# A change to a kernel

A Trainium2 kernel in Tile. Each change is traced through the code before it is run; then its result is given, and at the end why.

## The inputs

From the reference program:

~~~python
D_MODEL = 1024
BATCH = 1
SEQ = 512
DEPTH = 1
ROPE_THETA = 500000.0
EPS = 1e-6
Q_BLOCK = 128
D_FF = 2816
MLA_HEADS = 8
MLA_Q_RANK = 256
MLA_KV_RANK = 128
MLA_NOPE = 64
MLA_ROPE = 32
MLA_V = 64
MLA_WIDTH = MLA_HEADS * MLA_V
DIFF_HEADS = 4
DIFF_HEAD_DIM = 64
DIFF_ROT = DIFF_HEAD_DIM // 4
DIFF_WIDTH = DIFF_HEADS * 2 * DIFF_HEAD_DIM
IN_SPLITS = (MLA_Q_RANK, MLA_KV_RANK, MLA_ROPE, DIFF_WIDTH, DIFF_WIDTH, DIFF_WIDTH, D_MODEL, D_MODEL)
IN_COLS = sum(IN_SPLITS)
kernel_name = "hybrid_mla_diffattn_gated_macaron"
_first_inputs = setup_inputs
_narrow_inputs = setup_inputs
~~~

The reference program's inputs, by name, type and shape:

~~~text
x: float32 [1, 512, 1024]
positions: int32 [1, 512]
ffn1_norm: float32 [1, 1024]
ffn1_w_gate: float32 [1, 1024, 2816]
ffn1_w_up: float32 [1, 1024, 2816]
ffn1_w_down: float32 [1, 2816, 1024]
mix_norm: float32 [1, 1024]
w_in: float32 [1, 1024, 4000]
mla_q_norm: float32 [1, 256]
mla_w_uq: float32 [1, 256, 768]
mla_kv_norm: float32 [1, 128]
mla_w_ukv: float32 [1, 128, 1024]
diff_lam_q1: float32 [1, 64]
diff_lam_k1: float32 [1, 64]
diff_lam_q2: float32 [1, 64]
diff_lam_k2: float32 [1, 64]
diff_subln: float32 [1, 128]
w_proj_mla: float32 [1, 512, 1024]
w_proj_diff: float32 [1, 512, 1024]
w_out: float32 [1, 1024, 1024]
ffn2_norm: float32 [1, 1024]
ffn2_w_gate: float32 [1, 1024, 2816]
ffn2_w_up: float32 [1, 1024, 2816]
ffn2_w_down: float32 [1, 2816, 1024]
final_norm: float32 [1024]
~~~

## The kernel

This version passes the check below.

~~~python
import math
from contextlib import ExitStack
import concourse.bass as bass
import concourse.tile as tile
from concourse import mybir
from concourse._compat import with_exitstack
F32 = mybir.dt.float32
F32R = mybir.dt.float32r
I32 = mybir.dt.int32
AF = mybir.ActivationFunctionType
ALU = mybir.AluOpType
AX = mybir.AxisListType
P = 128
T = 512
NB = T // P
DM = 1024
KT = DM // P
FF = 2816
FT = FF // P
EPS = 1e-6
NH = 8
NOPE = 64
ROPE = 32
VD = 64
DH = 4
HD = 64
ROT = 16
MLA_SCALE = (NOPE + ROPE) ** -0.5
DIFF_SCALE = HD ** -0.5
LAM_INIT = 0.8 - 0.6 * math.exp(-0.3 * 0)
TWO_PI = 2.0 * math.pi
C1 = 6.28125
C2 = TWO_PI - C1
PI_LO = 3.1415925
MAGIC = 12582912.0
RSQRT_MAGIC = float(0x5F3759DF)
BIG = 1e30
def as_f32(ap):
    return ap.bitcast(F32)
@with_exitstack
def hybrid_layer_kernel(ctx: ExitStack, tc: tile.TileContext, x, positions,
                        ffn1_norm, ffn1_w_gate, ffn1_w_up, ffn1_w_down, mix_norm, w_in,
                        mla_q_norm, mla_w_uq, mla_kv_norm, mla_w_ukv,
                        diff_lam_q1, diff_lam_k1, diff_lam_q2, diff_lam_k2, diff_subln,
                        w_proj_mla, w_proj_diff, w_out,
                        ffn2_norm, ffn2_w_gate, ffn2_w_up, ffn2_w_down, final_norm,
                        rope_const, out):
    nc = tc.nc
    vec, act, pool, pe = nc.vector, nc.scalar, nc.gpsimd, nc.tensor
    const = ctx.enter_context(tc.tile_pool(name="const", bufs=1))
    small = ctx.enter_context(tc.tile_pool(name="small", bufs=4))
    wraw = ctx.enter_context(tc.tile_pool(name="wraw", bufs=2))
    wspl = ctx.enter_context(tc.tile_pool(name="wspl", bufs=3))
    psum = ctx.enter_context(tc.tile_pool(name="psum", bufs=2, space=bass.MemoryType.PSUM))
    BANKS = dict(gb=3, sc=2, tp=2, pv=1)
    def bank(tag="gb"):
        return psum.tile([P, T], F32, name="bank_" + tag, tag=tag, bufs=BANKS[tag])
    ident = const.tile([P, P], F32, name="ident")
    pool.memset(ident, 1.0)
    pool.affine_select(out=ident, in_=ident, compare_op=ALU.is_equal, fill=0.0, base=0,
                       pattern=[[-1, P]], channel_multiplier=1)
    ones = const.tile([P, 1], F32, name="ones")
    pool.memset(ones, 1.0)
    cmask = const.tile([P, T], F32, name="cmask")
    pool.memset(cmask, 0.0)
    pool.affine_select(out=cmask[:, T - P:T], in_=cmask[:, T - P:T], compare_op=ALU.is_ge, fill=-BIG,
                       base=0, pattern=[[-1, P]], channel_multiplier=1)
    def load(view, eng=None):
        _, a, b = view.shape
        t = wraw.tile([P, a, b], F32, name="raw", tag="raw")
        (eng or nc.sync).dma_start(out=t, in_=view)
        return t
    def split(src, shape=None):
        shape = list(shape or src.shape)
        hi = wspl.tile(shape, F32R, name="whi", tag="whi")
        lo = wspl.tile(shape, F32R, name="wlo", tag="wlo")
        act.copy(hi, src)
        vec.tensor_tensor(out=lo, in0=src, in1=as_f32(hi), op=ALU.subtract)
        return hi, lo
    def kview(w, c0, c1):
        return w[0].rearrange("(a p) n -> p a n", p=P)[:, :, c0:c1]
    def mm3(ps, wh, wl, xh, xl, start, stop):
        pe.matmul(ps, wl, xh, start=start, stop=False)
        pe.matmul(ps, wh, xh, start=False, stop=False)
        pe.matmul(ps, wh, xl, start=False, stop=stop)
    def gemm(ps, whl, sel, xs):
        wh, wl = whl
        n = len(xs)
        for k, (xh, xl) in enumerate(xs):
            mm3(ps, sel(wh, k), sel(wl, k), xh, xl, k == 0, k == n - 1)
    def kcols(w, k):
        return w[:, k, :]
    GROWS = 28
    grow = const.tile([GROWS, P], F32, name="grow")
    r0 = 0
    gcol = {}
    for name, ap, n in (("ffn1", ffn1_norm, 8), ("mix", mix_norm, 8), ("ffn2", ffn2_norm, 8),
                        ("q", mla_q_norm, 2), ("kv", mla_kv_norm, 1), ("sub", diff_subln, 1)):
        act.dma_start(out=grow[r0:r0 + n, :], in_=ap.rearrange("o (a p) -> (o a) p", p=P))
        gcol[name] = r0
        r0 += n
    def rsqrt_cols(ssq, inv_n, n, name):
        v = small.tile([P, n], F32, name="rs_v")
        vec.tensor_scalar(out=v, in0=ssq, scalar1=inv_n, scalar2=EPS, op0=ALU.mult, op1=ALU.add)
        i = small.tile([P, n], I32, name="rs_i")
        vec.tensor_scalar(out=i, in0=v.bitcast(I32), scalar1=1, scalar2=None, op0=ALU.logical_shift_right)
        y = small.tile([P, n], F32, name=name, tag="rs_y")
        vec.tensor_scalar(out=y.bitcast(I32), in0=i, scalar1=-1.0, scalar2=RSQRT_MAGIC,
                          op0=ALU.mult, op1=ALU.add)
        h = small.tile([P, n], F32, name="rs_h")
        vec.tensor_scalar(out=h, in0=v, scalar1=-0.5, scalar2=None, op0=ALU.mult)
        for _ in range(3):
            t = small.tile([P, n], F32, name="rs_t")
            vec.tensor_tensor(out=t, in0=y, in1=y, op=ALU.mult)
            vec.tensor_tensor(out=t, in0=t, in1=h, op=ALU.mult)
            vec.scalar_tensor_tensor(out=y, in0=t, scalar=1.5, in1=y, op0=ALU.add, op1=ALU.mult)
        return y
    def bcast_cols(r):
        ps = bank("sc")
        for tb in range(NB):
            pe.matmul(ps[:, tb * P:(tb + 1) * P], r[:, tb:tb + 1].broadcast_to([P, P]), ident,
                      start=True, stop=True)
        return ps
    def ssq_cols(sq):
        ps = bank("sc")
        for tb in range(NB):
            pe.matmul(ps[:, tb:tb + 1], sq[:, tb * P:(tb + 1) * P], ones, start=True, stop=True)
        return ps[:, 0:NB]
    Rb = const.tile([P, T], F32, name="Rb")
    dram = ctx.enter_context(tc.tile_pool(name="dram", bufs=1, space=bass.MemoryType.DRAM))
    x1d = dram.tile([KT, P, T], F32, name="x1d")
    xg_stack = ExitStack()
    xgp = xg_stack.enter_context(tc.tile_pool(name="xgp", bufs=KT))
    ffn1_stack = ExitStack()
    xpool = ffn1_stack.enter_context(tc.tile_pool(name="xpool", bufs=1))
    work = ffn1_stack.enter_context(tc.tile_pool(name="work", bufs=2))
    xt = [xpool.tile([P, T], F32, name=f"xt{k}") for k in range(KT)]
    def gain_split(src, gain):
        xh = xgp.tile([P, T], F32R, name="xh", tag="xh")
        xl = xgp.tile([P, T], F32R, name="xl", tag="xl")
        act.activation(xh, src, AF.Copy, scale=gain)
        vec.scalar_tensor_tensor(out=xl, in0=src, scalar=gain, in1=as_f32(xh), op0=ALU.mult, op1=ALU.subtract)
        return xh, xl
    def set_R(r):
        ps = bcast_cols(r)
        vec.tensor_copy(Rb, ps)
    tbl = ExitStack()
    tcs = tbl.enter_context(tc.tile_pool(name="tcs", bufs=1, side="right"))
    tbl_a = ExitStack()
    tqk = tbl_a.enter_context(tc.tile_pool(name="tqk", bufs=1, side="right"))
    with tc.tile_pool(name="xnat", bufs=1) as xnp:
        gc = const.tile([P, GROWS], F32, name="gc")
        xn = xnp.tile([P, NB, DM], F32, name="xn")
        for c in range(4):
            cs = slice(c * 256, (c + 1) * 256)
            nc.sync.dma_start(out=xn[:, :, cs], in_=x[0].rearrange("(b p) d -> p b d", p=P)[:, :, cs])
        gps = bank("pv")
        pe.transpose(gps[:, 0:GROWS], grow, ident[0:GROWS, 0:GROWS])
        vec.tensor_copy(gc, gps[:, 0:GROWS])
        def gain(name, k):
            c = gcol[name] + k
            return gc[:, c:c + 1]
        xg = []
        for k in range(KT):
            ps = bank(("sc", "tp")[k % 2])
            for tb in range(NB):
                pe.transpose(ps[:, tb * P:(tb + 1) * P], xn[:, tb, k * P:(k + 1) * P], ident)
            xg.append(gain_split(ps, gain("ffn1", k)))
            if k % 2:
                act.copy(xt[k], ps)
            else:
                vec.tensor_copy(xt[k], ps)
        ssq = small.tile([P, NB], F32, name="ssq0")
        for tb in range(NB):
            junk = xnp.tile([P, DM], F32, name="junk", tag="junk")
            act.activation(junk, xn[:, tb, :], AF.Square, accum_out=ssq[:, tb:tb + 1])
        set_R(rsqrt_cols(ssq, 1.0 / DM, NB, "r0"))
    def sumsq_add(work, acc, k, src):
        if k == 0:
            vec.tensor_tensor(out=acc, in0=src, in1=src, op=ALU.mult)
        else:
            sq = work.tile([P, T], F32, name="sq", tag="sq")
            act.activation(sq, src, AF.Square)
            vec.tensor_tensor(out=acc, in0=acc, in1=sq, op=ALU.add)
    def ffn_up(work, hp, w_gate, w_up, xg, extra=None):
        hs = []
        for f2 in range(FT // 2):
            if extra is not None:
                extra(f2)
            raw_g = load(kview(w_gate, f2 * 256, (f2 + 1) * 256))
            raw_u = load(kview(w_up, f2 * 256, (f2 + 1) * 256))
            for s in range(2):
                ps_g, ps_u = bank(), bank()
                gemm(ps_g, split(raw_g[:, :, s * P:(s + 1) * P]), kcols, xg)
                gemm(ps_u, split(raw_u[:, :, s * P:(s + 1) * P]), kcols, xg)
                g = work.tile([P, T], F32, name="g", tag="g")
                u = work.tile([P, T], F32, name="u", tag="u")
                vec.tensor_tensor(out=g, in0=ps_g, in1=Rb, op=ALU.mult)
                act.activation(g, g, AF.Silu)
                vec.tensor_tensor(out=u, in0=ps_u, in1=Rb, op=ALU.mult)
                vec.scalar_tensor_tensor(out=g, in0=g, scalar=0.5, in1=u, op0=ALU.mult, op1=ALU.mult)
                hh = hp.tile([P, T], F32R, name="hh", tag="hh")
                hl = hp.tile([P, T], F32R, name="hl", tag="hl")
                act.copy(hh, g)
                vec.tensor_tensor(out=hl, in0=g, in1=as_f32(hh), op=ALU.subtract)
                hs.append((hh, hl))
        return hs
    rc = const.tile([P, 20], F32, name="rc")
    act.dma_start(out=rc, in_=rope_const)
    tables = [(tqk if j < 3 else tcs).tile([P, T], F32, name=f"table{j}") for j in range(5)]
    t_even, t_odd, t_kr, t_cos, t_sin = tables
    def rope_table(f2):
        j = f2 - 2
        if not 0 <= j < 5:
            return
        c = rc[:, 4 * j:4 * j + 4]
        t = tables[j]
        pos = work.tile([P, T], I32, name="pos", tag="sq")
        act.dma_start(out=pos, in_=positions[0].partition_broadcast(P))
        a = work.tile([P, T], F32, name="ang", tag="g")
        kk = work.tile([P, T], F32, name="kk", tag="u")
        vec.tensor_copy(a, pos)
        vec.tensor_scalar(out=a, in0=a, scalar1=c[:, 0:1], scalar2=None, op0=ALU.mult)
        vec.tensor_scalar(out=kk, in0=a, scalar1=c[:, 1:2], scalar2=1.0 / TWO_PI, op0=ALU.add, op1=ALU.mult)
        vec.tensor_scalar(out=kk, in0=kk, scalar1=MAGIC, scalar2=None, op0=ALU.add)
        vec.tensor_scalar(out=kk, in0=kk, scalar1=MAGIC, scalar2=None, op0=ALU.subtract)
        vec.scalar_tensor_tensor(out=a, in0=kk, scalar=-C1, in1=a, op0=ALU.mult, op1=ALU.add)
        vec.scalar_tensor_tensor(out=a, in0=kk, scalar=-C2, in1=a, op0=ALU.mult, op1=ALU.add)
        vec.tensor_scalar(out=a, in0=a, scalar1=c[:, 1:2], scalar2=PI_LO, op0=ALU.add, op1=ALU.min)
        vec.tensor_scalar(out=a, in0=a, scalar1=-PI_LO, scalar2=None, op0=ALU.max)
        act.activation(t, a, AF.Sin)
        vec.tensor_scalar(out=t, in0=t, scalar1=c[:, 2:3], scalar2=c[:, 3:4], op0=ALU.mult, op1=ALU.add)
    with tc.tile_pool(name="h1", bufs=FT) as hp:
        hs = ffn_up(work, hp, ffn1_w_gate, ffn1_w_up, xg, rope_table)
        xg = []
        acc = work.tile([P, T], F32, name="acc", tag="u")
        wd = ffn1_w_down[0].rearrange("(a p) n -> p a n", p=P)
        for n2 in range(KT // 2):
            pss = [bank(), bank()]
            for f0, f1 in ((0, 8), (8, 16), (16, 22)):
                raw = load(wd[:, f0:f1, n2 * 256:(n2 + 1) * 256])
                for s in range(2):
                    wh, wl = split(raw[:, :, s * P:(s + 1) * P])
                    for f in range(f0, f1):
                        mm3(pss[s], wh[:, f - f0, :], wl[:, f - f0, :], hs[f][0], hs[f][1], f == 0, f == FT - 1)
            for s in range(2):
                k = n2 * 2 + s
                vec.tensor_tensor(out=xt[k], in0=xt[k], in1=pss[s], op=ALU.add)
                pool.dma_start(out=x1d[k], in_=xt[k])
                xg.append(gain_split(xt[k], gain("mix", k)))
                sumsq_add(work, acc, k, xt[k])
    r1 = rsqrt_cols(ssq_cols(acc), 1.0 / DM, NB, "r1")
    r1c = const.tile([P, NB], F32, name="r1c")
    vec.tensor_copy(r1c, r1)
    set_R(r1)
    ffn1_stack.close()
    off = dict(cq=0, ckv=256, kr=384, dq=416, dk=928, dv=1440, gm=1952, gd=2976)
    mix = ExitStack()
    ymp = mix.enter_context(tc.tile_pool(name="ymp", bufs=NH // 2))
    ep = mix.enter_context(tc.tile_pool(name="ep", bufs=3))
    zp = mix.enter_context(tc.tile_pool(name="zp", bufs=2))
    qad = dram.tile([DH, 4, 64, T], F32, name="qad")
    kad = dram.tile([DH, 4, 64, T], F32, name="kad")
    kld = dram.tile([DH, P, T], F32, name="kld")
    gd_ = {nm: dram.tile([KT, P, T], F32, name=f"{nm}_d") for nm in ("gm", "gd")}
    dvd = dram.tile([P, DH, NB, 2, P], F32, name="dvd")
    mla = ExitStack()
    ml = mla.enter_context(tc.tile_pool(name="ml", bufs=1))
    lat = ExitStack()
    lt = lat.enter_context(tc.tile_pool(name="lt", bufs=1))
    tmp_stack = ExitStack()
    tp = tmp_stack.enter_context(tc.tile_pool(name="tp", bufs=1))
    for t in (t_kr, t_cos, t_sin):
        vec.tensor_tensor(out=t, in0=t, in1=Rb, op=ALU.mult)
    lamv = tp.tile([P, 4, HD], F32, name="lamv")
    for j, ap in enumerate((diff_lam_q1, diff_lam_k1, diff_lam_q2, diff_lam_k2)):
        act.dma_start(out=lamv[:, j, :], in_=ap[0].partition_broadcast(P))
    nlam = const.tile([P, 1], F32, name="nlam")
    lsum = small.tile([P, 2], F32, name="lsum")
    for j in range(2):
        lj = small.tile([P, HD], F32, name="lj", bufs=1)
        vec.tensor_tensor(out=lj, in0=lamv[:, 2 * j, :], in1=lamv[:, 2 * j + 1, :], op=ALU.mult)
        vec.tensor_reduce(out=lsum[:, j:j + 1], in_=lj, axis=AX.X, op=ALU.add)
    act.activation(lsum, lsum, AF.Exp)
    vec.tensor_tensor(out=nlam, in0=lsum[:, 0:1], in1=lsum[:, 1:2], op=ALU.subtract)
    vec.tensor_scalar(out=nlam, in0=nlam, scalar1=-1.0, scalar2=-LAM_INIT, op0=ALU.mult, op1=ALU.add)
    rep = tp.tile([P, P], F32, name="rep")
    vec.tensor_copy(rep[:, 0:32], ident[:, 0:32])
    for j in range(1, 4):
        vec.tensor_tensor(out=rep[:, 0:32], in0=rep[:, 0:32], in1=ident[:, 32 * j:32 * j + 32], op=ALU.add)
    for j in range(1, 4):
        vec.tensor_copy(rep[:, 32 * j:32 * j + 32], rep[:, 0:32])
    def lat_norm(pss, gname, inv_n, name):
        hls = []
        sqa = ep.tile([P, T], F32, name="lsq", tag="e")
        for j, ps in enumerate(pss):
            z = ep.tile([P, T], F32, name="z", tag="e")
            vec.tensor_tensor(out=z, in0=ps, in1=Rb, op=ALU.mult)
            zh = lt.tile([P, T], F32R, name=f"{name}h{j}")
            zl = lt.tile([P, T], F32R, name=f"{name}l{j}")
            g = gain(gname, j)
            act.activation(zh, z, AF.Copy, scale=g)
            vec.scalar_tensor_tensor(out=zl, in0=z, scalar=g, in1=as_f32(zh), op0=ALU.mult, op1=ALU.subtract)
            hls.append((zh, zl))
            if j == 0:
                act.activation(sqa, z, AF.Square)
            else:
                act.activation(z, z, AF.Square)
                vec.tensor_tensor(out=sqa, in0=sqa, in1=z, op=ALU.add)
        return hls, rsqrt_cols(ssq_cols(sqa), inv_n, NB, f"r_{name}")
    raw = load(kview(w_in, 0, 256))
    ps_c = [bank(), bank()]
    for j in range(2):
        gemm(ps_c[j], split(raw[:, :, j * P:(j + 1) * P]), kcols, xg)
    cq, rq = lat_norm(ps_c, "q", 1.0 / 256, "cq")
    rq_ps = bcast_cols(rq)
    for t in (t_even, t_odd):
        vec.tensor_tensor(out=t, in0=t, in1=rq_ps, op=ALU.mult)
    raw = load(kview(w_in, 256, 416))
    ps_c = bank()
    gemm(ps_c, split(raw[:, :, 0:P]), kcols, xg)
    ckv, rkv = lat_norm([ps_c], "kv", 1.0 / 128, "ckv")
    ch, cl = ckv[0]
    rkvb = lt.tile([P, T], F32, name="rkvb")
    vec.tensor_copy(rkvb, bcast_cols(rkv))
    wkr = tp.tile([P, KT, P], F32R, name="wkr")
    for d, s0, s1 in ((0, 0, 32), (32, 16, 32), (48, 0, 16)):
        n = s1 - s0
        src = raw[:, :, P + s0:P + s1]
        act.copy(wkr[:, :, d:d + n], src)
        vec.tensor_tensor(out=wkr[:, :, 64 + d:64 + d + n], in0=src, in1=as_f32(wkr[:, :, d:d + n]),
                          op=ALU.subtract)
    ps_k = bank()
    for k in range(KT):
        pe.matmul(ps_k, wkr[:, k, :], xg[k][0], start=(k == 0), stop=False)
        pe.matmul(ps_k, wkr[:, k, :], xg[k][1], start=False, stop=(k == KT - 1))
    krt = tp.tile([P, T], F32, name="krt")
    vec.tensor_tensor(out=krt, in0=ps_k, in1=t_kr, op=ALU.mult)
    ps_kr = bank()
    pe.matmul(ps_kr, rep, krt, start=True, stop=True)
    kt_h = [ml.tile([P, T], F32R, name=f"kth{o}") for o in range(2)]
    kt_l = [ml.tile([P, T], F32R, name=f"ktl{o}") for o in range(2)]
    for o in range(2):
        rows = slice(64, 128) if o == 0 else slice(0, 64)
        act.copy(kt_h[o][rows, :], ps_kr[rows, :])
        vec.tensor_tensor(out=kt_l[o][rows, :], in0=ps_kr[rows, :], in1=as_f32(kt_h[o][rows, :]), op=ALU.subtract)
    pss = [bank(t) for t in ("gb", "gb", "gb", "pv")]
    dvv = w_in[0].rearrange("(a p) n -> p a n", p=P)[:, :, off["dv"]:off["dv"] + 512]
    for k4 in range(2):
        raw = load(dvv[:, 4 * k4:4 * k4 + 4, :])
        for k2 in range(2):
            wh, wl = split(raw[:, 2 * k2:2 * k2 + 2, :])
            for kk in range(2):
                k = 4 * k4 + 2 * k2 + kk
                for tb in range(NB):
                    ts = slice(tb * P, (tb + 1) * P)
                    xh, xl = xg[k][0][:, ts], xg[k][1][:, ts]
                    pe.matmul(pss[tb], xh, wl[:, kk, :], start=(k == 0), stop=False)
                    pe.matmul(pss[tb], xh, wh[:, kk, :], start=False, stop=False)
                    pe.matmul(pss[tb], xl, wh[:, kk, :], start=False, stop=(k == KT - 1))
    for tb in range(NB):
        vh = zp.tile([P, T], F32R, name="vh", tag="zh")
        vl = zp.tile([P, T], F32R, name="vl", tag="zl")
        act.activation(vh, pss[tb], AF.Copy, scale=r1c[:, tb:tb + 1])
        vec.scalar_tensor_tensor(out=vl, in0=pss[tb], scalar=r1c[:, tb:tb + 1], in1=as_f32(vh),
                                 op0=ALU.mult, op1=ALU.subtract)
        nc.sync.dma_start(out=dvd[:, :, tb, 0, :], in_=as_f32(vh).rearrange("p (h c) -> p h c", c=P))
        nc.sync.dma_start(out=dvd[:, :, tb, 1, :], in_=as_f32(vl).rearrange("p (h c) -> p h c", c=P))
    tmp_stack.close()
    up_stack = ExitStack()
    up = up_stack.enter_context(tc.tile_pool(name="up", bufs=1))
    rawq = wraw.tile([P, 2, NH, NOPE + ROPE], F32, name="rawq", tag="raw")
    nc.sync.dma_start(out=rawq, in_=mla_w_uq[0].rearrange("(a p) (h c) -> p a h c", p=P, c=NOPE + ROPE))
    uqh = up.tile([P, 2, NH, P], F32R, name="uqh")
    uql = up.tile([P, 2, NH, P], F32R, name="uql")
    even = ((0, 0, 96), (96, 80, 96), (112, 64, 80))
    odd = ((64, 0, 64), (32, 64, 96), (0, 80, 96), (16, 64, 80))
    for a in range(2):
        for o, cs in ((0, even), (1, odd)):
            for d, s0, s1 in cs:
                dh = uqh[:, a, o::2, d:d + s1 - s0]
                src = rawq[:, a, o::2, s0:s1]
                act.copy(dh, src)
                vec.tensor_tensor(out=uql[:, a, o::2, d:d + s1 - s0], in0=src, in1=as_f32(dh), op=ALU.subtract)
    qf = []
    for h in range(NH):
        ps = bank()
        for a in range(2):
            mm3(ps, uqh[:, a, h, :], uql[:, a, h, :], cq[a][0], cq[a][1], a == 0, a == 1)
        q = ml.tile([P, T], F32, name=f"qf{h}")
        vec.tensor_tensor(out=q, in0=ps, in1=(t_even, t_odd)[h % 2], op=ALU.mult)
        qf.append(q)
    up_stack.close()
    up = up_stack.enter_context(tc.tile_pool(name="up_kv", bufs=1))
    rawkv = wraw.tile([P, NH, P], F32, name="rawkv", tag="raw")
    nc.sync.dma_start(out=rawkv, in_=mla_w_ukv[0].rearrange("p (h c) -> p h c", c=P))
    kvh = up.tile([P, 2, NH, NOPE], F32R, name="kvh")
    kvl = up.tile([P, 2, NH, NOPE], F32R, name="kvl")
    src = rawkv.rearrange("p h (g c) -> p g h c", g=2)
    act.copy(kvh, src)
    vec.tensor_tensor(out=kvl, in0=src, in1=as_f32(kvh), op=ALU.subtract)
    kf = []
    for pr in range(NH // 2):
        ps = bank()
        sel = slice(2 * pr, 2 * pr + 2)
        mm3(ps, kvh[:, 0, sel, :].rearrange("p h c -> p (h c)"), kvl[:, 0, sel, :].rearrange("p h c -> p (h c)"),
            ch, cl, True, True)
        k = ml.tile([P, T], F32, name=f"kf{pr}")
        vec.tensor_tensor(out=k, in0=ps, in1=rkvb, op=ALU.mult)
        kf.append(k)
    vt = ml.tile([P, NB, NH // 2, 2, P], F32R, name="vt")
    for tb in range(NB):
        ps = bank()
        ts = slice(tb * P, (tb + 1) * P)
        pe.matmul(ps, ch[:, ts], kvl[:, 1], start=True, stop=False)
        pe.matmul(ps, ch[:, ts], kvh[:, 1], start=False, stop=False)
        pe.matmul(ps, cl[:, ts], kvh[:, 1], start=False, stop=True)
        pv = ps.rearrange("p (a o c) -> p a o c", o=2, c=VD)
        for o in range(2):
            hi = vt[:, tb, :, o, o * 64:o * 64 + 64]
            lo = vt[:, tb, :, o, 64 - o * 64:128 - o * 64]
            act.activation(hi, pv[:, :, o, :], AF.Copy, scale=rkv[:, tb:tb + 1])
            vec.scalar_tensor_tensor(out=lo, in0=pv[:, :, o, :], scalar=rkv[:, tb:tb + 1], in1=as_f32(hi),
                                     op0=ALU.mult, op1=ALU.subtract)
    up_stack.close()
    lat.close()
    tbl_a.close()
    def softmax_block(ps, i, scale, nmax, den):
        n = (i + 1) * P
        e = ep.tile([P, T], F32, name="e", tag="e")
        vec.tensor_tensor_reduce(out=ps[:, 0:n], in0=ps[:, 0:n], in1=cmask[:, T - n:T], op0=ALU.add, op1=ALU.min,
                                 scale=-scale, scalar=3e38, accum_out=nmax)
        act.activation(e[:, 0:n], ps[:, 0:n], AF.Exp, bias=nmax, scale=-1.0, accum_out=den)
        return e
    ptp = mla.enter_context(tc.tile_pool(name="ptp", bufs=2))
    ym = []
    for pr in range(NH // 2):
        for o in range(2):
            rows = slice(o * 64, o * 64 + 64)
            act.copy(kt_h[o][rows, :], kf[pr][rows, :])
            vec.tensor_tensor(out=kt_l[o][rows, :], in0=kf[pr][rows, :], in1=as_f32(kt_h[o][rows, :]),
                              op=ALU.subtract)
        yf = ptp.tile([P, T], F32, name="yf", tag="yf", bufs=1)
        for o in range(2):
            h = 2 * pr + o
            qh = ptp.tile([P, T], F32R, name="qh", tag="qh")
            ql = ptp.tile([P, T], F32R, name="ql", tag="ql")
            act.copy(qh, qf[h])
            vec.tensor_tensor(out=ql, in0=qf[h], in1=as_f32(qh), op=ALU.subtract)
            pth = ptp.tile([P, 13, P], F32R, name="pth", tag="pth")
            ptl = ptp.tile([P, 13, P], F32R, name="ptl", tag="ptl")
            for i in range(NB):
                n = (i + 1) * P
                qs = slice(i * P, (i + 1) * P)
                ps = bank("sc")
                mm3(ps[:, 0:n], qh[:, qs], ql[:, qs], kt_h[o][:, 0:n], kt_l[o][:, 0:n], True, True)
                st = small.tile([P, 3], F32, name="st", tag="st", bufs=8)
                e = softmax_block(ps, i, MLA_SCALE, st[:, 0:1], st[:, 1:2])
                vec.reciprocal(st[:, 2:3], st[:, 1:2])
                vec.tensor_scalar(out=e[:, 0:n], in0=e[:, 0:n], scalar1=st[:, 2:3], scalar2=None, op0=ALU.mult)
                ps = bank("tp")
                for j in range(i + 1):
                    pe.transpose(ps[:, j * P:(j + 1) * P], e[:, j * P:(j + 1) * P], ident)
                pv = ps[:, 0:n].rearrange("p (j c) -> p j c", c=P)
                blocks = slice(i, i + 3 * i + 1, 3)
                act.copy(pth[:, blocks, :], pv)
                vec.tensor_tensor(out=ptl[:, blocks, :], in0=pv, in1=as_f32(pth[:, blocks, :]), op=ALU.subtract)
            ps = bank("pv")
            for j in range(NB):
                qs = slice(j * P, T)
                ks = slice(4 * j, 3 * j + NB)
                pe.matmul(ps[:, qs], vt[:, j, pr, o, :], pth[:, ks, :], start=(j == 0), stop=False)
                pe.matmul(ps[:, qs], vt[:, j, pr, o, :], ptl[:, ks, :], start=False, stop=(j == NB - 1))
            hi, lo = slice(o * 64, o * 64 + 64), slice(64 - o * 64, 128 - o * 64)
            act.copy(yf[hi, :], ps[lo, :])
            vec.tensor_tensor(out=yf[hi, :], in0=ps[hi, :], in1=yf[hi, :], op=ALU.add)
        yh = ymp.tile([P, T], F32R, name="ymh", tag="ymh")
        yl = ymp.tile([P, T], F32R, name="yml", tag="yml")
        act.copy(yh, yf)
        vec.tensor_tensor(out=yl, in0=yf, in1=as_f32(yh), op=ALU.subtract)
        ym.append((yh, yl))
    mla.close()
    def make_gates(nm):
        for n2 in range(KT // 2):
            raw = load(kview(w_in, off[nm] + n2 * 256, off[nm] + (n2 + 1) * 256))
            for s in range(2):
                ps = bank()
                gemm(ps, split(raw[:, :, s * P:(s + 1) * P]), kcols, xg)
                g = zp.tile([P, T], F32, name="gate", tag="z")
                vec.tensor_tensor(out=g, in0=ps, in1=Rb, op=ALU.mult)
                act.activation(g, g, AF.Tanh, scale=0.5)
                nc.sync.dma_start(out=gd_[nm][n2 * 2 + s], in_=g)
    make_gates("gm")
    sws = [zp.tile([P, T], F32, name=f"sw{j}", bufs=1) for j in range(2)]
    for t in sws:
        pool.memset(t, 0.0)
    raws = {}
    def diff_qk(h):
        h2, s = divmod(h, 2)
        for j, nm in enumerate(("dq", "dk")):
            if s == 0:
                raws[nm] = load(kview(w_in, off[nm] + h2 * 256, off[nm] + (h2 + 1) * 256))
            ps = bank()
            gemm(ps, split(raws[nm][:, :, s * P:(s + 1) * P]), kcols, xg)
            zr = zp.tile([P, T], F32, name="zr", bufs=1)
            act.copy(zr, ps)
            sw = sws[j]
            for r in (0, 64):
                nc.sync.dma_start(out=sw[r:r + 8, :], in_=zr[r + 8:r + 16, :])
                nc.sync.dma_start(out=sw[r + 8:r + 16, :], in_=zr[r:r + 8, :])
            z = zp.tile([P, T], F32, name="z")
            vec.tensor_tensor(out=z, in0=ps, in1=t_cos, op=ALU.mult)
            vec.tensor_tensor(out=sw, in0=sw, in1=t_sin, op=ALU.mult)
            vec.tensor_tensor(out=z, in0=z, in1=sw, op=ALU.add)
            zh = zp.tile([P, T], F32R, name="zh", tag="zh")
            zl = zp.tile([P, T], F32R, name="zl", tag="zl")
            act.copy(zh, z)
            vec.tensor_tensor(out=zl, in0=z, in1=as_f32(zh), op=ALU.subtract)
            hi = [as_f32(zh[64 * u:64 * u + 64, :]) for u in range(2)]
            if nm == "dq":
                for u in range(2):
                    nc.sync.dma_start(out=qad[h, 3 * u], in_=hi[u])
                nc.sync.dma_start(out=qad[h, 1:3].rearrange("s r t -> (s r) t"), in_=as_f32(zl))
            else:
                for u in range(4):
                    nc.sync.dma_start(out=kad[h, u], in_=hi[u // 2])
                nc.sync.dma_start(out=kld[h], in_=as_f32(zl))
    gp = mix.enter_context(tc.tile_pool(name="gp", bufs=1))
    df_stack = ExitStack()
    df = df_stack.enter_context(tc.tile_pool(name="df", bufs=2))
    subg = const.tile([P, 1], F32, name="subg")
    vec.tensor_scalar(out=subg, in0=gain("sub", 0), scalar1=1.0 - LAM_INIT, scalar2=None, op0=ALU.mult)
    yd = []
    for h in range(DH):
        diff_qk(h)
        qa = df.tile([P, 2, T], F32R, name="qa")
        ka = df.tile([P, 2, T], F32R, name="ka")
        kl = df.tile([P, T], F32R, name="kl")
        dv = df.tile([P, NB, 2 * P], F32R, name="dv")
        act.dma_start(out=as_f32(qa), in_=qad[h].rearrange("(s a) r t -> (a r) s t", s=2))
        act.dma_start(out=as_f32(ka), in_=kad[h].rearrange("(s a) r t -> (a r) s t", s=2))
        act.dma_start(out=as_f32(kl), in_=kld[h])
        act.dma_start(out=as_f32(dv), in_=dvd[:, h].rearrange("p b u c -> p b (u c)"))
        o4 = df.tile([P, NB, P], F32, name="o4")
        hst = small.tile([P, 8, NB], F32, name="hst", bufs=2)
        for i in range(NB):
            n = (i + 1) * P
            qs = slice(i * P, (i + 1) * P)
            es = []
            for s in range(2):
                rs = slice(s * 64, s * 64 + 64)
                ps = bank("sc")
                pe.matmul(ps[:, 0:n], qa[:, s, qs], ka[:, s, 0:n], start=True, stop=False)
                pe.matmul(ps[:, 0:n], qa[rs, s, qs], kl[rs, 0:n], start=False, stop=True)
                es.append(softmax_block(ps, i, DIFF_SCALE, hst[:, s, i:i + 1], hst[:, 2 + s, i:i + 1]))
            e1, e2 = es
            c = hst[:, 4, i:i + 1]
            vec.reciprocal(c, hst[:, 3, i:i + 1])
            vec.tensor_scalar(out=c, in0=c, scalar1=hst[:, 2, i:i + 1], scalar2=nlam, op0=ALU.mult, op1=ALU.mult)
            vec.scalar_tensor_tensor(out=e1[:, 0:n], in0=e2[:, 0:n], scalar=c, in1=e1[:, 0:n],
                                     op0=ALU.mult, op1=ALU.add)
            pt = [df.tile([P, T], F32R, name=f"pt{s}") for s in range(2)]
            ps = bank("tp")
            for j in range(i + 1):
                pe.transpose(ps[:, j * P:(j + 1) * P], e1[:, j * P:(j + 1) * P], ident)
            act.copy(pt[0][:, 0:n], ps[:, 0:n])
            vec.tensor_tensor(out=pt[1][:, 0:n], in0=ps[:, 0:n], in1=as_f32(pt[0][:, 0:n]), op=ALU.subtract)
            ps = bank("pv")
            for j in range(i + 1):
                for s in range(2):
                    pe.matmul(ps[:, 0:2 * P], pt[s][:, j * P:(j + 1) * P], dv[:, j, :],
                              start=(j == 0 and s == 0), stop=(j == i and s == 1))
            o = o4[:, i, :]
            act.copy(o, ps[:, P:2 * P])
            vec.tensor_tensor(out=o, in0=ps[:, 0:P], in1=o, op=ALU.add)
            osq = df.tile([P, P], F32, name="osq")
            act.activation(osq, o, AF.Square, accum_out=hst[:, 5, i:i + 1])
        r1_ = hst[:, 6, :]
        vec.reciprocal(r1_, hst[:, 2, :])
        vec.tensor_tensor(out=hst[:, 7, :], in0=r1_, in1=r1_, op=ALU.mult)
        vec.tensor_tensor(out=hst[:, 7, :], in0=hst[:, 7, :], in1=hst[:, 5, :], op=ALU.mult)
        rn = rsqrt_cols(hst[:, 7, :], 1.0 / (2 * HD), NB, "r_o")
        vec.tensor_tensor(out=rn, in0=rn, in1=r1_, op=ALU.mult)
        yps = bank("tp")
        for i in range(NB):
            vec.tensor_scalar(out=o4[:, i, :], in0=o4[:, i, :], scalar1=rn[:, i:i + 1], scalar2=None, op0=ALU.mult)
            pe.transpose(yps[:, i * P:(i + 1) * P], o4[:, i, :], ident)
        yh = gp.tile([P, T], F32R, name=f"ydh{h}")
        yl = gp.tile([P, T], F32R, name=f"ydl{h}")
        act.activation(yh, yps, AF.Copy, scale=subg)
        vec.scalar_tensor_tensor(out=yl, in0=yps, scalar=subg, in1=as_f32(yh), op0=ALU.mult, op1=ALU.subtract)
        yd.append((yh, yl))
    make_gates("gd")
    sums = [gp.tile([P, T], F32, name=f"sum{n}") for n in range(KT)]
    def project(wp, ys, nm, n2):
        raw = load(kview(wp, n2 * 256, (n2 + 1) * 256))
        for s in range(2):
            ps = bank()
            gemm(ps, split(raw[:, :, s * P:(s + 1) * P]), kcols, ys)
            n = n2 * 2 + s
            g = gp.tile([P, T], F32, name="gate", bufs=3)
            act.dma_start(out=g, in_=gd_[nm][n])
            if nm == "gm":
                vec.scalar_tensor_tensor(out=sums[n], in0=g, scalar=1.0, in1=ps, op0=ALU.add, op1=ALU.mult)
            else:
                vec.scalar_tensor_tensor(out=g, in0=g, scalar=1.0, in1=ps, op0=ALU.add, op1=ALU.mult)
                vec.tensor_tensor(out=sums[n], in0=sums[n], in1=g, op=ALU.add)
    for n2 in range(KT // 2):
        project(w_proj_mla, ym, "gm", n2)
    df_stack.close()
    tbl.close()
    mg = []
    mgs = ExitStack()
    x2p = ctx.enter_context(tc.tile_pool(name="x2p", bufs=1, side="right"))
    x2n = x2p.tile([P, NB, DM], F32, name="x2n")
    mgp = mgs.enter_context(tc.tile_pool(name="mgp", bufs=KT, side="right"))
    for n2 in range(KT // 2):
        project(w_proj_diff, yd, "gd", n2)
        for n in (2 * n2, 2 * n2 + 1):
            g = sums[n]
            mh = mgp.tile([P, T], F32R, name="mh")
            ml_ = mgp.tile([P, T], F32R, name="ml")
            act.copy(mh, g)
            vec.tensor_tensor(out=ml_, in0=g, in1=as_f32(mh), op=ALU.subtract)
            mg.append((mh, ml_))
    mix.close()
    xr = mgs.enter_context(tc.tile_pool(name="xr", bufs=3))
    acc = xr.tile([P, T], F32, name="acc2", bufs=1)
    xg = []
    for n2 in range(KT // 2):
        raw = load(kview(w_out, n2 * 256, (n2 + 1) * 256))
        for s in range(2):
            k = n2 * 2 + s
            xk = xr.tile([P, T], F32, name="xk")
            act.dma_start(out=xk, in_=x1d[k])
            ps = bank()
            gemm(ps, split(raw[:, :, s * P:(s + 1) * P]), kcols, mg)
            vec.scalar_tensor_tensor(out=xk, in0=ps, scalar=0.5, in1=xk, op0=ALU.mult, op1=ALU.add)
            xg.append(gain_split(xk, gain("ffn2", k)))
            sumsq_add(xr, acc, k, xk)
            ps = bank("tp")
            for tb in range(NB):
                pe.transpose(ps[:, tb * P:(tb + 1) * P], xk[:, tb * P:(tb + 1) * P], ident)
            act.copy(x2n[:, :, k * P:(k + 1) * P], ps.rearrange("p (b c) -> p b c", c=P))
    set_R(rsqrt_cols(ssq_cols(acc), 1.0 / DM, NB, "r2"))
    mgs.close()
    hp = ctx.enter_context(tc.tile_pool(name="h2", bufs=FT, side="right"))
    wk = ExitStack()
    hs = ffn_up(wk.enter_context(tc.tile_pool(name="work2", bufs=2)), hp, ffn2_w_gate, ffn2_w_up, xg)
    wk.close()
    xg_stack.close()
    fin = ctx.enter_context(tc.tile_pool(name="fin", bufs=1))
    gfin = fin.tile([P, DM], F32, name="gfin")
    act.dma_start(out=gfin, in_=final_norm.partition_broadcast(P))
    wd = ffn2_w_down[0].rearrange("(a p) n -> p a n", p=P)
    pss = [[bank(a), bank(b)] for a, b in (("sc", "sc"), ("tp", "tp"), ("pv", "gb"), ("gb", "gb"))]
    def down(tb, f, wh, wl, halves=(0, 1)):
        hh, hl = hs[f]
        ts = slice(tb * P, (tb + 1) * P)
        for half in halves:
            cs = slice(half * T, (half + 1) * T)
            ps = pss[tb][half]
            pe.matmul(ps, hh[:, ts], wl[:, cs], start=(f == 0), stop=False)
            pe.matmul(ps, hh[:, ts], wh[:, cs], start=False, stop=False)
            pe.matmul(ps, hl[:, ts], wh[:, cs], start=False, stop=(f == FT - 1))
    NLAST = 4
    last = []
    for f2 in range(FT // 2):
        raw = load(wd[:, 2 * f2:2 * f2 + 2, :])
        for s in range(2):
            f = 2 * f2 + s
            if f < FT - NLAST:
                wh, wl = split(raw[:, s, :])
                for tb in range(NB):
                    down(tb, f, wh, wl)
            else:
                wh = fin.tile([P, DM], F32R, name=f"lwh{f}")
                wl = fin.tile([P, DM], F32R, name=f"lwl{f}")
                act.copy(wh, raw[:, s, :])
                vec.tensor_tensor(out=wl, in0=raw[:, s, :], in1=as_f32(wh), op=ALU.subtract)
                last.append((f, wh, wl))
    for tb in range(NB):
        for half in range(2):
            for f, wh, wl in last:
                down(tb, f, wh, wl, (half,))
        xo = x2n[:, tb, :]
        fs = small.tile([P, 2], F32, name="fs")
        for half in range(2):
            cs = slice(half * T, (half + 1) * T)
            vec.tensor_tensor(out=xo[:, cs], in0=xo[:, cs], in1=pss[tb][half], op=ALU.add)
            junk = fin.tile([P, T], F32, name="junk", bufs=2)
            act.activation(junk, xo[:, cs], AF.Square, accum_out=fs[:, half:half + 1])
        fsum = small.tile([P, 1], F32, name="fsum")
        vec.tensor_tensor(out=fsum, in0=fs[:, 0:1], in1=fs[:, 1:2], op=ALU.add)
        rf = rsqrt_cols(fsum, 1.0 / DM, 1, "rf")
        for half in range(2):
            cs = slice(half * T, (half + 1) * T)
            vec.scalar_tensor_tensor(out=xo[:, cs], in0=xo[:, cs], scalar=rf, in1=gfin[:, cs],
                                     op0=ALU.mult, op1=ALU.mult)
            nc.sync.dma_start(out=out[0, tb * P:(tb + 1) * P, cs], in_=xo[:, cs])
_INS = ['x', 'positions', 'ffn1_norm', 'ffn1_w_gate', 'ffn1_w_up', 'ffn1_w_down', 'mix_norm', 'w_in',
        'mla_q_norm', 'mla_w_uq', 'mla_kv_norm', 'mla_w_ukv', 'diff_lam_q1', 'diff_lam_k1', 'diff_lam_q2',
        'diff_lam_k2', 'diff_subln', 'w_proj_mla', 'w_proj_diff', 'w_out', 'ffn2_norm', 'ffn2_w_gate',
        'ffn2_w_up', 'ffn2_w_down', 'final_norm']
_OUTS = [((1, T, DM), 'float32')]
def _rope_const():
    import numpy as np
    def freqs(rot):
        return np.power(5e5, -2.0 * np.arange(rot // 2) / rot)
    def rows(kinds):
        c = np.zeros((P, 4), np.float64)
        c[:, 3] = 0.0
        for p, (kind, f) in enumerate(kinds):
            if kind == "one":
                c[p] = (0, 0, 0, 1)
            elif kind == "zero":
                c[p] = (0, 0, 0, 0)
            elif kind == "cos":
                c[p] = (f, math.pi / 2, 1, 0)
            else:
                c[p] = (f, 0, 1, 0)
        return c
    f32_, f16_ = freqs(ROPE), freqs(ROT)
    one = [("one", 0)]
    cos32 = [("cos", f) for f in f32_] * 2
    sin32 = [("sin", -f) for f in f32_] + [("sin", f) for f in f32_]
    dcos = [("cos", f) for f in f16_] * 2 + one * (HD - ROT)
    dsin = [("sin", -f) for f in f16_] + [("sin", f) for f in f16_] + [("zero", 0)] * (HD - ROT)
    ts = (one * 64 + cos32 + sin32, sin32 + cos32 + one * 64, (cos32 + sin32) * 2, dcos * 2, dsin * 2)
    return np.ascontiguousarray(np.concatenate([rows(t) for t in ts], axis=1).astype(np.float32))
def kernel(**inputs):
    import numpy as _np
    import concourse.bacc as _bacc
    import concourse.tile as _tile
    from concourse.bass_utils import run_bass_kernel_spmd as _run
    nc = _bacc.Bacc("TRN2", target_bir_lowering=False, num_devices=1)
    arrays, args = {}, []
    feeds = [(n, _np.ascontiguousarray(inputs[n])) for n in _INS] + [("rope_const", _rope_const())]
    for name, a in feeds:
        arrays[f"in_{name}_dram"] = a
        args.append(nc.dram_tensor(f"in_{name}_dram", a.shape, mybir.dt.from_np(a.dtype), kind="ExternalInput").ap())
    for i, (shape, dtype) in enumerate(_OUTS):
        dt = mybir.dt.from_np(_np.dtype(dtype))
        args.append(nc.dram_tensor(f"out_{i}_dram", shape, dt, kind="ExternalOutput").ap())
    with _tile.TileContext(nc) as tc:
        hybrid_layer_kernel(tc, *args)
    r = _run(nc, [arrays], core_ids=[0])
    return r.results[0]["out_0_dram"]
~~~

## The check

Each version is built for the chip and then run in the instruction-level simulator with its race detector on. The run must end, and the outputs must be finite and agree with the reference within bounds. A version can fail by a data race, a semaphore race, a deadlock, NaN or inf, wrong values, a read of memory that it has not written, or a refusal by the build. The simulator fills memory that was never written with NaN and refuses most reads of bytes that still belong to an earlier tile. Tile gives a tile its slot at its first write; tiles of one tag take their slots in the order in which the code first writes them, while other ready work may be reordered; a deadlock over slots is found when the kernel is built.

## Change 1, to the kernel above

~~~diff
--- before.py
+++ after.py
@@ -151,9 +151,13 @@
     with tc.tile_pool(name="xnat", bufs=1) as xnp:
         gc = const.tile([P, GROWS], F32, name="gc")
         xn = xnp.tile([P, NB, DM], F32, name="xn")
+        xv = x[0].rearrange("(b p) d -> p b d", p=P)
+        early = []
         for c in range(4):
             cs = slice(c * 256, (c + 1) * 256)
-            nc.sync.dma_start(out=xn[:, :, cs], in_=x[0].rearrange("(b p) d -> p b d", p=P)[:, :, cs])
+            nc.sync.dma_start(out=xn[:, :, cs], in_=xv[:, :, cs])
+            if c < 2:
+                early.append(load(kview((ffn1_w_gate, ffn1_w_up)[c], 0, P)))
         gps = bank("pv")
         pe.transpose(gps[:, 0:GROWS], grow, ident[0:GROWS, 0:GROWS])
         vec.tensor_copy(gc, gps[:, 0:GROWS])
@@ -170,11 +174,16 @@
                 act.copy(xt[k], ps)
             else:
                 vec.tensor_copy(xt[k], ps)
-        ssq = small.tile([P, NB], F32, name="ssq0")
-        for tb in range(NB):
-            junk = xnp.tile([P, DM], F32, name="junk", tag="junk")
-            act.activation(junk, xn[:, tb, :], AF.Square, accum_out=ssq[:, tb:tb + 1])
-        set_R(rsqrt_cols(ssq, 1.0 / DM, NB, "r0"))
+        def first_R():
+            ssq = small.tile([P, NB], F32, name="ssq0")
+            for tb in range(NB):
+                junk = xnp.tile([P, DM], F32, name="junk", tag="junk")
+                act.activation(junk, xn[:, tb, :], AF.Square, accum_out=ssq[:, tb:tb + 1])
+            set_R(rsqrt_cols(ssq, 1.0 / DM, NB, "r0"))
+        ps_first = [bank(), bank()]
+        for w, ps in zip(early, ps_first):
+            gemm(ps, split(w), kcols, xg)
+        first_R()
     def sumsq_add(work, acc, k, src):
         if k == 0:
             vec.tensor_tensor(out=acc, in0=src, in1=src, op=ALU.mult)
@@ -182,41 +191,49 @@
             sq = work.tile([P, T], F32, name="sq", tag="sq")
             act.activation(sq, src, AF.Square)
             vec.tensor_tensor(out=acc, in0=acc, in1=sq, op=ALU.add)
-    def ffn_up(work, hp, w_gate, w_up, xg, extra=None):
+    def ffn_up(work, hp, w_gate, w_up, xg, first=None, extra=None):
         hs = []
-        for f2 in range(FT // 2):
+        def finish(ps_g, ps_u):
+            g = work.tile([P, T], F32, name="g", tag="g")
+            u = work.tile([P, T], F32, name="u", tag="u")
+            vec.tensor_tensor(out=g, in0=ps_g, in1=Rb, op=ALU.mult)
+            act.activation(g, g, AF.Silu)
+            vec.tensor_tensor(out=u, in0=ps_u, in1=Rb, op=ALU.mult)
+            vec.scalar_tensor_tensor(out=g, in0=g, scalar=0.5, in1=u, op0=ALU.mult, op1=ALU.mult)
+            hh = hp.tile([P, T], F32R, name="hh", tag="hh")
+            hl = hp.tile([P, T], F32R, name="hl", tag="hl")
+            act.copy(hh, g)
+            vec.tensor_tensor(out=hl, in0=g, in1=as_f32(hh), op=ALU.subtract)
+            hs.append((hh, hl))
+        f = 0
+        if first is not None:
+            finish(*first)
+            f = 1
+        while f < FT:
             if extra is not None:
-                extra(f2)
-            raw_g = load(kview(w_gate, f2 * 256, (f2 + 1) * 256))
-            raw_u = load(kview(w_up, f2 * 256, (f2 + 1) * 256))
-            for s in range(2):
+                extra(f)
+            n = 1 if f % 2 else 2
+            raw_g = load(kview(w_gate, f * P, (f + n) * P))
+            raw_u = load(kview(w_up, f * P, (f + n) * P))
+            for s in range(n):
                 ps_g, ps_u = bank(), bank()
                 gemm(ps_g, split(raw_g[:, :, s * P:(s + 1) * P]), kcols, xg)
                 gemm(ps_u, split(raw_u[:, :, s * P:(s + 1) * P]), kcols, xg)
-                g = work.tile([P, T], F32, name="g", tag="g")
-                u = work.tile([P, T], F32, name="u", tag="u")
-                vec.tensor_tensor(out=g, in0=ps_g, in1=Rb, op=ALU.mult)
-                act.activation(g, g, AF.Silu)
-                vec.tensor_tensor(out=u, in0=ps_u, in1=Rb, op=ALU.mult)
-                vec.scalar_tensor_tensor(out=g, in0=g, scalar=0.5, in1=u, op0=ALU.mult, op1=ALU.mult)
-                hh = hp.tile([P, T], F32R, name="hh", tag="hh")
-                hl = hp.tile([P, T], F32R, name="hl", tag="hl")
-                act.copy(hh, g)
-                vec.tensor_tensor(out=hl, in0=g, in1=as_f32(hh), op=ALU.subtract)
-                hs.append((hh, hl))
+                finish(ps_g, ps_u)
+            f += n
         return hs
     rc = const.tile([P, 20], F32, name="rc")
-    act.dma_start(out=rc, in_=rope_const)
+    pool.dma_start(out=rc, in_=rope_const)
     tables = [(tqk if j < 3 else tcs).tile([P, T], F32, name=f"table{j}") for j in range(5)]
     t_even, t_odd, t_kr, t_cos, t_sin = tables
-    def rope_table(f2):
-        j = f2 - 2
-        if not 0 <= j < 5:
+    def rope_table(f):
+        j = f // 2 - 2
+        if f % 2 or not 0 <= j < 5:
             return
         c = rc[:, 4 * j:4 * j + 4]
         t = tables[j]
         pos = work.tile([P, T], I32, name="pos", tag="sq")
-        act.dma_start(out=pos, in_=positions[0].partition_broadcast(P))
+        pool.dma_start(out=pos, in_=positions[0].partition_broadcast(P))
         a = work.tile([P, T], F32, name="ang", tag="g")
         kk = work.tile([P, T], F32, name="kk", tag="u")
         vec.tensor_copy(a, pos)
@@ -231,7 +248,7 @@
         act.activation(t, a, AF.Sin)
         vec.tensor_scalar(out=t, in0=t, scalar1=c[:, 2:3], scalar2=c[:, 3:4], op0=ALU.mult, op1=ALU.add)
     with tc.tile_pool(name="h1", bufs=FT) as hp:
-        hs = ffn_up(work, hp, ffn1_w_gate, ffn1_w_up, xg, rope_table)
+        hs = ffn_up(work, hp, ffn1_w_gate, ffn1_w_up, xg, ps_first, rope_table)
         xg = []
         acc = work.tile([P, T], F32, name="acc", tag="u")
         wd = ffn1_w_down[0].rearrange("(a p) n -> p a n", p=P)
@@ -274,7 +291,7 @@
         vec.tensor_tensor(out=t, in0=t, in1=Rb, op=ALU.mult)
     lamv = tp.tile([P, 4, HD], F32, name="lamv")
     for j, ap in enumerate((diff_lam_q1, diff_lam_k1, diff_lam_q2, diff_lam_k2)):
-        act.dma_start(out=lamv[:, j, :], in_=ap[0].partition_broadcast(P))
+        pool.dma_start(out=lamv[:, j, :], in_=ap[0].partition_broadcast(P))
     nlam = const.tile([P, 1], F32, name="nlam")
     lsum = small.tile([P, 2], F32, name="lsum")
     for j in range(2):
@@ -480,28 +497,23 @@
         vec.tensor_tensor(out=yl, in0=yf, in1=as_f32(yh), op=ALU.subtract)
         ym.append((yh, yl))
     mla.close()
-    def make_gates(nm):
-        for n2 in range(KT // 2):
-            raw = load(kview(w_in, off[nm] + n2 * 256, off[nm] + (n2 + 1) * 256))
-            for s in range(2):
-                ps = bank()
-                gemm(ps, split(raw[:, :, s * P:(s + 1) * P]), kcols, xg)
-                g = zp.tile([P, T], F32, name="gate", tag="z")
-                vec.tensor_tensor(out=g, in0=ps, in1=Rb, op=ALU.mult)
-                act.activation(g, g, AF.Tanh, scale=0.5)
-                nc.sync.dma_start(out=gd_[nm][n2 * 2 + s], in_=g)
-    make_gates("gm")
+    def make_gates(nm, n2):
+        raw = load(kview(w_in, off[nm] + n2 * 256, off[nm] + (n2 + 1) * 256))
+        for s in range(2):
+            ps = bank()
+            gemm(ps, split(raw[:, :, s * P:(s + 1) * P]), kcols, xg)
+            g = zp.tile([P, T], F32, name="gate", tag="z")
+            vec.tensor_tensor(out=g, in0=ps, in1=Rb, op=ALU.mult)
+            act.activation(g, g, AF.Tanh, scale=0.5)
+            nc.sync.dma_start(out=gd_[nm][n2 * 2 + s], in_=g)
     sws = [zp.tile([P, T], F32, name=f"sw{j}", bufs=1) for j in range(2)]
     for t in sws:
         pool.memset(t, 0.0)
-    raws = {}
     def diff_qk(h):
-        h2, s = divmod(h, 2)
         for j, nm in enumerate(("dq", "dk")):
-            if s == 0:
-                raws[nm] = load(kview(w_in, off[nm] + h2 * 256, off[nm] + (h2 + 1) * 256))
+            raw = load(kview(w_in, off[nm] + h * P, off[nm] + (h + 1) * P))
             ps = bank()
-            gemm(ps, split(raws[nm][:, :, s * P:(s + 1) * P]), kcols, xg)
+            gemm(ps, split(raw), kcols, xg)
             zr = zp.tile([P, T], F32, name="zr", bufs=1)
             act.copy(zr, ps)
             sw = sws[j]
@@ -525,6 +537,12 @@
                 for u in range(4):
                     nc.sync.dma_start(out=kad[h, u], in_=hi[u // 2])
                 nc.sync.dma_start(out=kld[h], in_=as_f32(zl))
+    make_gates("gm", 0)
+    make_gates("gm", 1)
+    make_gates("gm", 2)
+    diff_qk(0)
+    make_gates("gm", 3)
+    diff_qk(1)
     gp = mix.enter_context(tc.tile_pool(name="gp", bufs=1))
     df_stack = ExitStack()
     df = df_stack.enter_context(tc.tile_pool(name="df", bufs=2))
@@ -532,7 +550,6 @@
     vec.tensor_scalar(out=subg, in0=gain("sub", 0), scalar1=1.0 - LAM_INIT, scalar2=None, op0=ALU.mult)
     yd = []
     for h in range(DH):
-        diff_qk(h)
         qa = df.tile([P, 2, T], F32R, name="qa")
         ka = df.tile([P, 2, T], F32R, name="ka")
         kl = df.tile([P, T], F32R, name="kl")
@@ -590,7 +607,9 @@
         act.activation(yh, yps, AF.Copy, scale=subg)
         vec.scalar_tensor_tensor(out=yl, in0=yps, scalar=subg, in1=as_f32(yh), op0=ALU.mult, op1=ALU.subtract)
         yd.append((yh, yl))
-    make_gates("gd")
+        make_gates("gd", h)
+        if h + 2 < DH:
+            diff_qk(h + 2)
     sums = [gp.tile([P, T], F32, name=f"sum{n}") for n in range(KT)]
     def project(wp, ys, nm, n2):
         raw = load(kview(wp, n2 * 256, (n2 + 1) * 256))
@@ -651,7 +670,7 @@
     xg_stack.close()
     fin = ctx.enter_context(tc.tile_pool(name="fin", bufs=1))
     gfin = fin.tile([P, DM], F32, name="gfin")
-    act.dma_start(out=gfin, in_=final_norm.partition_broadcast(P))
+    pool.dma_start(out=gfin, in_=final_norm.partition_broadcast(P))
     wd = ffn2_w_down[0].rearrange("(a p) n -> p a n", p=P)
     pss = [[bank(a), bank(b)] for a, b in (("sc", "sc"), ("tp", "tp"), ("pv", "gb"), ("gb", "gb"))]
     def down(tb, f, wh, wl, halves=(0, 1)):
~~~

### Trace

1. The diff, in order.
 - xnat block: the view `xv` is named; two `load(kview(..., 0, P))` are interleaved with the four x loads (pool `wraw`, tag `raw`, 2 slots).
 - The r0 block becomes `first_R()`. Before it, two `gemm`s go into `ps_first` (tag `gb`, 3 banks) through `split` (tags `whi`/`wlo`, 3 slots each).
 - `ffn_up`: a `first` parameter, `finish`, and a `while f < FT` loop with `n` of 1 or 2 blocks.
 - `rc`, `pos`, `lamv`, `gfin`: the DMA issuer moves from `act` to `pool`.
 - `rope_table(f)`: index `f // 2 - 2`, with odd f returning.
 - `make_gates(nm, n2)`: one column pair per call. `diff_qk(h)`: a 128-column load per head, and `raws` is gone.
 - Call order: gm 0, 1, 2, diff_qk(0), gm 3, diff_qk(1); then in the head loop gd h and diff_qk(h + 2).

2. Early loads. `kview(w, 0, P)` has shape [128, 8, 128], so `load` makes a tile of 8·128·4 = 4096 bytes per partition. The `raw` tag is sized to its largest tile, 8·256·4 = 8192 bytes, so there is no growth. Could two early tiles hold both slots while something else needs one? The next `raw` tiles are `raw_g` and `raw_u` at f = 1. Both early tiles have their last readers in `split(w)`, written before `first_R`, and those readers need only `wspl` slots. `whi` takes slots 0 and 1 of 3, each 4096 bytes. Both `raw` slots therefore come free without any later load.

3. Is `split(w)` legal when `w` is the whole tile rather than a slice? `split` uses `src.shape`, `act.copy(hi, src)` and a `tensor_tensor` with `src`. Whole tiles already go to `act.copy(hh, g)`, and `shape` is what `tile_like` has to read from a tile. `hi` becomes [128, 8, 128], and `kcols(w, k)` gives `w[:, k, :]`, a [128, 128] stationary operand. The copies are F32 to F32R on ACT and a DVE subtract in SBUF, both legal.

4. `ps_first`. Two `gb` banks get eight trips of `mm3` each: k = 0 with start=True on the first matmul, k = 3 all accumulating, k = 7 with stop=True on the last. Each group has its own bank, and the Trainium skill's PSUM page says a first matmul clears bits over the whole bank, so separate banks keep the two sums apart. `xg` holds eight `gain_split` pairs, all appended before the gemms. Does `first_R` need a `gb` bank? `set_R` calls `bcast_cols`, which takes `bank("sc")`. The sc slots were last used by the transposes at even k, whose readers (`gain_split` and `vec.tensor_copy(xt[k], ps)`) precede it. No cycle there.

5. Does `finish(*first)` read `Rb` before it is written? `first_R()` runs inside the `with` block and its `vec.tensor_copy(Rb, ps)` is traced before `ffn_up` is called; the multiply `in0=ps_g, in1=Rb` is therefore a tracked read after write. `hh` and `hl` belong to pool `h1`, opened after `xnat` closes; their bytes may be those of `xn` and `junk`. The last readers and writers of those are the transposes and the four Square activations, which depend on nothing in `h1`. The release can complete, and Tile orders it.

6. Loop counts in `ffn_up`. With `first`: `finish` appends block 0, f = 1. Trip 1: n = 1, columns 128 to 256, one block, f = 2. Then n = 2: f = 2 covers 256 to 512, f = 12 covers 1536 to 1792, f = 20 covers 2560 to 2816, f = 22 stops. `hs` has 1 + 1 + 20 = 22 entries, matching `range(f0, f1)` up to 22. Without `first` (second FFN): f = 0, 2, ..., 20, which is 11 trips and 22 blocks. The n = 1 tile is [128, 8, 128] and `range(n)` reads only s = 0. Banks: `ps_first` holds two of three; at f = 1 `ps_g` takes the third and `ps_u` waits for the first `finish`, which was written earlier.

7. Rope tables. `rope_table(1)` returns on `f % 2`. f = 2 gives j = -1 and returns; f = 4 gives 0; f = 8 gives 2; f = 12 gives 4; f = 14 gives 5 and returns. All five tables are written before `t_kr` and the others are read. The positional call `ffn_up(work, hp, ffn1_w_gate, ffn1_w_up, xg, ps_first, rope_table)` matches `first=None, extra=None`.

8. DMAs moved to `pool`. Is any of them an operation that GpSimd cannot issue? `rc` is F32 to F32, `pos` I32 to I32, `lamv` and `gfin` F32 to F32; none transposes and none touches PSUM. The Trainium skill's DMA page makes only the transpose exclusive to HWDGE, and it lets a source repeat as a broadcast. The Pool queue is in order, so a waiting DMA could block a later one: `pos` waits on a `work` slot of tag `sq`, freed by the int-to-float copy of two tables earlier; `gfin` waits on freed pools, with nothing behind it on Pool in the code. Neither waits on a later Pool instruction.

9. Diff heads. Old columns for head h: off + (h // 2)·256 + (h % 2)·128 = off + 128h; new: off + 128h. h = 3 gives 384 to 512, the end of the 512-wide part. Producers: heads 0 and 1 before the loop, head 2 at the end of trip 0, head 3 at the end of trip 1, and the `h + 2 < DH` test stops trips 2 and 3. Each `qad[h]`, `kad[h]` and `kld[h]` is written ahead of its `act.dma_start` load, and each head has its own DRAM slice.

10. Could computing head 1 before head 0 is consumed overwrite shared state? `sws` is reused per call; rows 0–15 and 64–79 are rewritten by the four DMAs, and the other rows are 0 from the memset and stay 0 under `in1=t_sin`, whose values are finite. The memset precedes `diff_qk(0)`. `zh`, `zl` and `z` rotate over two slots and end in sync DMAs. Tile's dependencies cover these reuses.

11. Gates. gm 0 to 3 and gd 0 to 3 (h = 0..3) fill all eight slices of both arrays before `project` reads them. They use `gb` banks, apart from the heads' sc, tp and pv. `Rb`, `xg` and `t_cos`/`t_sin` stay live: `tbl.close()` and the next `set_R` come later. `raws` has no remaining reader. The `zp` tags and slot counts do not change, so space does not grow.

12. Nothing failing was found. The riskiest new access is `finish(*first)` reading the held `ps_first` banks and `Rb`; `first_R()`, written before the call and using only an sc bank, closes it. The remaining doubt is scheduling pressure on slots and queues. The forecast is a pass.

Verdict before the run: it passes the check (chance of passing: 88 in 100).

### Result

The version passed the check.

## Why change 1 passed

A near version deadlocked:

~~~text
DeadlockException: Deadlock detected!
Tile raw_4201 (needed by I-4202, InstDMACopy from kernel.py::71) is waiting for a slot of tag 'raw' (without tag= or offset=, a tile's tag is its name) of pool 'wraw' (bufs=2); all of that tag's slots are held by raw_4103, raw_4151.
Tile gate_5632 (needed by I-5633, InstDMACopy from kernel.py::624) is waiting for a slot of tag 'gate' (without tag= or offset=, a tile's tag is its name) of pool 'gp' (bufs=3); all of that tag's slots are held by gate_5570, gate_5590, gate_5612.
[cut]
~~~

From that version to this one:

~~~diff
--- before.py
+++ after.py
@@ -510,12 +510,9 @@
     for t in sws:
         pool.memset(t, 0.0)
-    raws = {}
     def diff_qk(h):
-        h2, s = divmod(h, 2)
         for j, nm in enumerate(("dq", "dk")):
-            if s == 0:
-                raws[nm] = load(kview(w_in, off[nm] + h2 * 256, off[nm] + (h2 + 1) * 256))
+            raw = load(kview(w_in, off[nm] + h * P, off[nm] + (h + 1) * P))
             ps = bank()
-            gemm(ps, split(raws[nm][:, :, s * P:(s + 1) * P]), kcols, xg)
+            gemm(ps, split(raw), kcols, xg)
             zr = zp.tile([P, T], F32, name="zr", bufs=1)
             act.copy(zr, ps)
~~~

The change could most easily have broken on the two `raw` slots of `wraw`. `diff_qk(0)`, `make_gates("gm", 3)` and `diff_qk(1)` now follow one another, and `make_gates` loads a `raw` tile. In this version `raw = load(kview(w_in, off[nm] + h * P, off[nm] + (h + 1) * P))` makes a tile whose only reader is `split(raw)` in the same call, so each slot comes free before the next load has to wait on later code.

The near version loaded 256 columns into `raws["dq"]` and `raws["dk"]` at even h and read their second halves in the next head's call. Assuming the same call order, both slots stay held over the gate load between them. That load needs a slot; the holders' last readers, the copies in `split`, come later in code, and the `whi` and `wlo` tiles they write queue behind those of the waiting gate block.

The message says `raw_4201` waits while `raw_4103` and `raw_4151` hold all of the tag; likely these are that gate load and the dq and dk tiles, since ids do not name them. The `gate` wait is likely downstream: `project` needs `raw` tiles too.

The rule, from the message and Tile's slot order: a slot is freed only after its tile's last use, here its last reader. The original kernel also had `raws`, but ran all gm gates before the heads and all gd gates after them, so no load fell between.

On a chip. No chip run of this version is shown, and a pass in the simulator leaves that open.

The trace in hindsight. The forecast was right. Step 9 came nearest, with columns and call order, and step 11 noted that `raws` has no remaining reader; neither asked which `raw` slots are held across `make_gates`, the risk that the near version shows. Step 2 asked that question only for the early loads.

Step 10 is false in "`zh`, `zl` and `z` rotate over two slots and end in sync DMAs": in `diff_qk`, `z` ends in `vec.tensor_tensor(out=zl, in0=z, ...)`; only `zh` and `zl` end in DMAs.

Step 3 guessed in resting `shape` on what `tile_like` has to read. The pass settles that `split` accepts whole tiles and settles the scheduling doubt in step 12.

To carry over. When loads are interleaved between calls that share a small tag, check whether a tile loaded in one call is last read in a later call: if such tiles hold every slot across another load of that tag, the build can deadlock.
